# A change to a kernel

A Trainium2 kernel in raw Bass. Each change is traced through the code before it is run; then its result is given, and at the end why.

## The inputs

From the reference program:

~~~python
D_MODEL = 2048
BATCH = 1
SEQ = 256
DEPTH = 1
GLA_HEADS = 4
GLA_DK = 256
GLA_DV = 512
GLA_GATE_RANK = 16
GLA_GATE_TEMP = 16.0
GLA_CHUNK = 64
DSA_HEADS = 16
DSA_HEAD_DIM = 128
IDX_HEADS = 16
IDX_DIM = 64
DSA_TOPK = 256
DSA_QBLOCK = 128
MEM_LEN = 256
XATTN_HEADS = 4
XATTN_HEAD_DIM = D_MODEL // XATTN_HEADS
PEER_HEADS = 8
PEER_NKEYS = 128
PEER_NEXPERTS = PEER_NKEYS * PEER_NKEYS
PEER_KEY_DIM = 256
PEER_HALF = PEER_KEY_DIM // 2
PEER_TOPK = 16
PEER_BLOCK = 64
ROPE_THETA = 10000.0
RMS_EPS = 1e-6
IN_WIDTHS = (
    GLA_HEADS * GLA_DK,
    GLA_HEADS * GLA_DK,
    GLA_HEADS * GLA_DV,
    GLA_HEADS * GLA_DV,
    GLA_GATE_RANK,
    DSA_HEADS * DSA_HEAD_DIM,
    DSA_HEAD_DIM,
    DSA_HEAD_DIM,
    IDX_HEADS * IDX_DIM,
    IDX_DIM,
    IDX_HEADS,
    D_MODEL,
    D_MODEL,
)
IN_DIM = sum(IN_WIDTHS)
kernel_name = "hybrid_gla_dsa_peer_block"
_drawn_inputs = setup_inputs
def setup_inputs(seed: int = 0) -> dict:
    key = jax.random.key(seed)
    ks = jax.random.split(key, 24)
    f32 = jnp.float32
    D = D_MODEL
    L = DEPTH
    def nrm(k, shape, scale):
        return jax.random.normal(k, shape, f32) * scale
    def gain(k, shape):
        return 1.0 + 0.02 * jax.random.normal(k, shape, f32)
    return {
        "x": nrm(ks[0], (BATCH, SEQ, D), 1.0),
        "mem": nrm(ks[1], (BATCH, MEM_LEN, D), 1.0),
        "positions": jnp.broadcast_to(jnp.arange(SEQ, dtype=jnp.int32), (BATCH, SEQ)),
        "norm_mix_g": gain(ks[2], (L, D)),
        "w_in": nrm(ks[3], (L, D, IN_DIM), D ** -0.5),
        "gla_gate_w2": nrm(ks[4], (L, GLA_GATE_RANK, GLA_HEADS * GLA_DK), GLA_GATE_RANK ** -0.5),
        "gla_gate_b": nrm(ks[5], (L, GLA_HEADS * GLA_DK), 0.1),
        "gla_head_norm_g": gain(ks[6], (L, GLA_HEADS, GLA_DV)),
        "w_proj_gla": nrm(ks[7], (L, GLA_HEADS * GLA_DV, D), (GLA_HEADS * GLA_DV) ** -0.5),
        "w_proj_dsa": nrm(ks[8], (L, DSA_HEADS * DSA_HEAD_DIM, D), (DSA_HEADS * DSA_HEAD_DIM) ** -0.5),
        "w_out": nrm(ks[9], (L, D, D), D ** -0.5),
        "norm_x_g": gain(ks[10], (L, D)),
        "norm_mem_g": gain(ks[11], (L, D)),
        "w_xq": nrm(ks[12], (L, D, XATTN_HEADS * XATTN_HEAD_DIM), D ** -0.5),
        "w_xk": nrm(ks[13], (L, D, XATTN_HEADS * XATTN_HEAD_DIM), D ** -0.5),
        "w_xv": nrm(ks[14], (L, D, XATTN_HEADS * XATTN_HEAD_DIM), D ** -0.5),
        "w_xo": nrm(ks[15], (L, XATTN_HEADS * XATTN_HEAD_DIM, D), (XATTN_HEADS * XATTN_HEAD_DIM) ** -0.5),
        "norm_ffn_g": gain(ks[16], (L, D)),
        "peer_wq": nrm(ks[17], (L, D, PEER_HEADS * PEER_KEY_DIM), D ** -0.5),
        "peer_sub_keys": nrm(ks[18], (L, PEER_HEADS, 2, PEER_NKEYS, PEER_HALF), PEER_HALF ** -0.5),
        "peer_u": nrm(ks[19], (L, PEER_NEXPERTS, D), D ** -0.5),
        "peer_v": nrm(ks[20], (L, PEER_NEXPERTS, D), 0.5),
        "norm_final_g": gain(ks[21], (D,)),
    }
def setup_inputs(seed=0):
    import zlib
    import numpy as np
    out = dict(_drawn_inputs(seed))
    spreads = {}
    factors = {'gla_head_norm_g': 2.787,
     'norm_x_g': 4.819,
     'norm_mem_g': 3.886,
     'norm_final_g': 7.622,
     'norm_ffn_g': 5.867}
    for name, (base, spread) in spreads.items():
        noise = np.random.default_rng([zlib.crc32(name.encode()), seed]).standard_normal(out[name].shape)
        drawn = base * np.exp(spread * noise) if base else spread * noise
        out[name] = jnp.asarray(drawn.astype(out[name].dtype))
    for name, factor in factors.items():
        out[name] = (out[name] * factor).astype(out[name].dtype)
    return out
~~~

## The kernel

This version passes the check below. Parts that the changes do not touch are left out, as marked.

~~~python
from contextlib import ExitStack, contextmanager
import numpy as np
import concourse.bass as bass
from concourse import mybir
F32 = mybir.dt.float32
F32R = mybir.dt.float32r
BF16 = mybir.dt.bfloat16
I32 = mybir.dt.int32
U32 = mybir.dt.uint32
ALU = mybir.AluOpType
ACT = mybir.ActivationFunctionType
AX = mybir.AxisListType
P = 128
T = 256
TT = T // P
D = 2048
KT = D // P
CH = 256
UQ = 4
UK = KT // UQ
# ... lines 21 to 23 left out
DSA_H, DH, IDX_H, IDX_D = 16, 128, 16, 64
TOPK = min(256, T // 4)
# ... lines 26 to 32 stand in the diff
EARLY = LATE[0]
# ... lines 34 to 49 stand in the diff
COLS_BY_VECTOR = 3
COLS = 6
ROWS_HELD = 2
MADE_AHEAD = 8
UNITS_A_GROUP = 7
# ... lines 55 to 69 left out
XV = WO + 4
XQ = XV + 4
XO = XQ + 4
PQ = XO + 4
END = PQ + 4
LEVELS = (64, 32, 16, 8, 4, 2, 1)
C_IDENT = 0
C_MASK = P
# ... lines 78 to 106 left out
        self.eng, self.sem, self.apart, self.base, self.n = eng, sem, apart, 0, 0
# ... lines 108 to 111 left out
        for ins in steps:
# ... lines 113 to 137 left out
def hybrid_block(nc, a):
    ctx = ExitStack()
    sems = {}
    def sem(name):
        if name not in sems:
            sems[name] = ctx.enter_context(nc.semaphore(name))
        return sems[name]
    base = (nc.sbuf_base + 63) // 64 * 64
    K = 1024
    def sb(name, shape, at, dt=F32):
        return nc.alloc_sbuf_tensor_at("b_" + name, [P] + list(shape), dt, offset=base + int(at))[:]
    RAW, HI, LO, ACTV, ATTN, HT, SCR, MRG, WRK, SML = (0, 32 * K, 48 * K, 64 * K, 96 * K, 128 * K, 144 * K, 160 * K,
# ... lines 150 to 201 left out
    hN = sb("hN", [TT, D], WRK)
    xnN = sb("xnN", [TT, D], HT)
    skN = sb("skN", [2 * PEER_H, P], MRG)
    skT = sb("skT", [2 * PEER_H, P], MRG + 8 * K)
    qp = sb("qp", [2, 2, T], MRG)
    sims = sb("sims", [GROUPS, 2, NKEYS], SCR)
    R = MRG + 4 * K
    sc2 = sb("sc2", [2, NKEYS], R + K)
# ... lines 210 to 229 stand in the diff
    consts = sb("consts", [C_END], SML)
    s1 = SML + 4 * ((C_END + 7) // 8 * 8)
# ... lines 232 to 242 left out
    turned = sb("turned", [3, T], SML + 4 * C_MASK)
    chosen = sb("chosen", [2, PTOP, PTOP], R + 2 * K)
    idx_all = sb("idx_all", [GROUPS * PTOP], s1 + 9 * K, U32)
# ... lines 246 to 258 left out
    gsum = sb("gsum", [8], s2 + 96)
    stat = sb("stat", [8], s2 + 128)
    gelu = sb("gelu", [PTOP], s2 + 288)
    isel_late = sb("isel_late", [2, PTOP], s2 + 480)
    dots = sb("dots", [EARLY * PTOP], s1 + 10 * K + 64)
# ... lines 264 to 268 left out
    ident = consts[:, C_IDENT:C_IDENT + P]
# ... lines 270 to 273 left out
    bank = [nc.alloc_psum_tensor(f"bank{n}", [P, 512], F32)[:] for n in range(8)]
# ... lines 275 to 279 left out
    units_used = sem("units_used")
    bank_free = [sem(f"bank_free{c}") for c in range(2)]
    def unit(p, c, q=0):
        return 8 * p + 4 * c + q
# ... lines 284 to 300 left out
    def multiply(pe, p, c, hi, lo, tokens_out=False, operand=None, behind=None):
# ... lines 302 to 323 left out
    def multiply_twin(pe, p, c, both, tokens_out=False, before=None, behind={}):
        wait(pe, bank_free[c], p)
        for q in range(UQ):
# ... lines 327 to 331 left out
            for wide in (True, False):
                if not wide and not tokens_out:
                    pe.wait_ge(w_split, unit(p, c, q) + 1)
                for n in range(2):
                    cols = slice(n * P, (n + 1) * P)
                    for k in range(UK):
                        kt = UK * q + k
                        first, last = q == 0 and k == 0, q == UQ - 1 and k == UK - 1
# ... lines 340 to 354 left out
    def evacuating(eng, split, p, evac, last=False):
# ... lines 356 to 381 left out
    def norm_scale(dve, link, tag, src, row, quarters=range(4)):
# ... lines 383 to 396 left out
    def operand_high(act, tag, src, hi):
        for q in range(4):
            if tag in NORMED:
                normed(act, tag, q + 1)
            act.activation(hi[:, 4 * q:4 * q + 4], src[:, 4 * q:4 * q + 4], ACT.Copy).then_inc(sem("operand_high"), 1)
# ... lines 402 to 404 left out
    def operand_low(eng, tag, src, hi, lo, pool=False, quarters=range(4)):
# ... lines 406 to 427 left out
    TURNED = ("x", "mem")
    def turn_in(pe, tag, src, steps=range(8)):
        before = nth(TURNED, tag, 8)
        for j in steps:
            wait(pe, sem("copied_in"), before + j - 3 if j > 3 else 0)
# ... lines 433 to 437 left out
    def copy_in(act, tag, dst, steps=range(8)):
        before = nth(TURNED, tag, 8)
        for j in steps:
# ... lines 441 to 453 stand in the diff
        if o < COLS_KEPT:
            return oct_kept[:, o]
        if o < COLS_KEPT + COLS_ASIDE:
            return oct_aside[:, o - COLS_KEPT]
        o -= COLS_KEPT + COLS_ASIDE
        return oct_ring[:, o] if o < COLS_RINGED else oct_kept[:, o - COLS_RINGED]
    def make_oct_cols(eng, o, done):
        for m in range(UNIT):
            at = P + UNIT * o + m
            ins = eng.tensor_scalar(oct_cols(o)[:, m], consts[:, C_IOTA:], turned[:, 1, at:at + 1], None, ALU.is_equal)
        ins.then_inc(sem(done), 1)
    def places(count, first, grow):
        place, back = [], []
        size = first
        for n in range(count):
            size += n in grow
# ... lines 470 to 477 stand in the diff
        return v_raw[tile_place[n // 2]][:, n % 2 * VCOLS:(n % 2 + 1) * VCOLS]
    def routes_in(g):
        extra = GROUPS - EARLY - 2
# ... lines 481 to 496 stand in the diff
        else:
            with eng.Fori(lo, hi) as i:
                body(i)
    FIRST_DQ, LAST_DQ = 2 * DQ, 2 * GB - 1
# ... lines 501 to 508 stand in the diff
    block = ctx.enter_context(nc.Block())
    @block.sync
    def _(sp):
        apart = Apart(sp, w_split)
        for half in range(2):
            d = slice(half * D // 2, (half + 1) * D // 2)
            sp.dma_start(xN[:, :, d], a["x"][0, :, d].rearrange("(t p) d -> p t d", p=P)).then_inc(sem(f"x_landed{half}"), 16)
        for dst, name, w in ((0, "i_k", IDX_D), (IDX_D, "i_k", IDX_D), (P, "d_k", DH), (2 * P, "d_v", DH), (3 * P, "i_w", IDX_H),
                             (3 * P + IDX_H, "g_low", RANK)):
# ... lines 518 to 521 left out
        def stream(first, lo, hi, w, col=0):
# ... lines 523 to 530 left out
        with sp.Fori(0, GLA_H) as h:
            load_pair(sp, apart, h * 3 + GL, [(w_in, h * DK + COL[n]) for n in ("g_q", "g_k")])
            load_pair(sp, apart, h * 3 + GL + 1, [(w_in, h * DV + COL["g_v"] + c * CH) for c in range(2)])
            load_pair(sp, apart, h * 3 + GL + 2, [(w_in, h * DV + COL["g_r"] + c * CH) for c in range(2)])
# ... lines 535 to 549 stand in the diff
        sp.wait_ge(sem("v_split"), 2 * NKEYS)
        sp.dma_start(gfin, a["norm_final_g"].partition_broadcast(P)).then_inc(sem("final_gain_landed"), 16)
        for t in range(TT):
            for n in range(4):
                sp.wait_ge(sem("out_ready"), 4 * t + n + 1)
                sp.dma_start(a["out"][0, t * P:(t + 1) * P, n * 512:(n + 1) * 512], hN[:, t, n * 512:(n + 1) * 512]
                             ).then_inc(sem("out_stored"), 16)
        sp.wait_ge(sem("out_stored"), 16 * TT * 4)
    @block.gpsimd
    def _(pool):
        apart = Apart(pool, sem("keep_ready"))
        def drop_hidden(out, in_, fill, done):
            pool.affine_select(out=out[:, 0:P], in_=in_[:, 0:P], compare_op=ALU.is_ge, fill=fill, base=0,
                               pattern=[[-1, P]], channel_multiplier=1)
            pool.affine_select(out=out[:, P:3 * P], in_=in_[:, P:3 * P], compare_op=ALU.is_ge, fill=fill, base=P,
                               pattern=[[-1, T]], channel_multiplier=1).then_inc(done, 1)
# ... lines 566 to 579 left out
        for t in range(TT):
            pool.dma_start(xnN[:, t], a["norm_ffn_g"][0].partition_broadcast(P)).then_inc(sem("ffn_gain_landed"), 16)
        u_rows = a["peer_u"][0]
        def gather_rows(g):
            pool.wait_ge(sem("routed"), g + 1)
            for k in range(PTOP):
# ... lines 586 to 628 stand in the diff
        for dst, src in ((gain_rows[G_MIX:G_X], a["norm_mix_g"][0].rearrange("(k p) -> k p", p=P)),
                         (gain_rows[G_X:G_MEM], a["norm_x_g"][0].rearrange("(k p) -> k p", p=P)),
# ... lines 631 to 635 left out
            act.dma_start(dst, src).then_inc(sem("gains_landed"), 16)
# ... lines 637 to 642 left out
        act.activation(stat[:, 0:2], gsum[:, 0:2], ACT.Sqrt, scale=1.0 / D, bias=const(EPSC)).then_inc(sem("x_root"), 1)
        copy_in(act, "x", hT, range(5, 8))
        act.wait_ge(sem("gains_turned"), 1)
        act.activation(gains, bank[7][:, 0:G_ROWS], ACT.Copy).then_inc(sem("gains_ready"), 1)
# ... lines 647 to 651 left out
        def swap_halves(src, w, done):
# ... lines 653 to 655 left out
            ins.then_inc(done, 1)
# ... lines 657 to 664 left out
        act.activation(low_rows, rows[:, :, DH + IDX_H:], ACT.Copy).then_inc(sem("small_copied"), 1)
# ... lines 666 to 718 left out
        def gate_step(first, gate_evac=sigmoid_gate):
# ... lines 720 to 730 left out
        act.activation(ge, ge, ACT.Exp, scale=-1.0).then_inc(sem("gate_exp"), 1)
# ... lines 732 to 838 left out
        for h in range(XH):
            def evac(p, c, h=h):
                multiplied(act, p, c)
                wait(act, sem("cross_scored"), h - 1)
                act.activation(qx[:, h % 2, 2 * c:2 * c + 2], proj[c], ACT.Copy).then_inc(bank_free[c], 1)
# ... lines 844 to 855 left out
        def turned_rows(i):
            for t in range(TT):
                act.wait_ge(sem("rows_turned"), 2 * i + t + 1)
                b = bank[2 + t]
                act.activation(scr[:, 2 * t:2 * t + 2].rearrange("p k t -> p (k t)"), b, ACT.Square,
                               accum_out=gsum[:, 4 * t + i:4 * t + i + 1])
                act.activation(hN[:, t, i * 512:(i + 1) * 512], b, ACT.Copy).then_inc(sem("h_rows"), 1)
# ... lines 863 to 875 left out
        def sims_out(j):
            act.wait_ge(sem("peer_scored"), j + 1)
            i, c = divmod(j, 2)
# ... lines 879 to 887 stand in the diff
            wait(act, sem("peer_scored"), j - 1)
            act.activation(qp[:, c], proj[c], ACT.Copy).then_inc(bank_free[c], 1)
        def peer_high(j, quarters):
            split_high(act, PQ + j // 2, j % 2, quarters)
        def gate_exp(g):
            act.wait_ge(sem("routed"), g + 1)
            act.activation(stat[:, 4:5], cv[:, 0:1], ACT.Copy, scale=-1.0).then_inc(sem("best_negated"), 1)
            act.wait_ge(sem("best_negated"), g + 1)
            act.activation(gates_all[:, g * PTOP:(g + 1) * PTOP], cv, ACT.Exp, bias=stat[:, 4:5],
# ... lines 897 to 904 stand in the diff
                at = UNIT * u + k
# ... lines 906 to 916 stand in the diff
                wait(act, sem("unit_spread"), u - ROWS_HELD + 1)
            apart_hot(distance(row, 0, u), distance(col_at(u), 1, u))
            act.activation(col_at(u), col_at(u), ACT.Relu, scale=-1.0, bias=1.0).then_inc(sem("cols_by_act"), 1)
            apart_hot(act.activation(row_ahead[:, u] if u < MADE_AHEAD else row, row, ACT.Relu, scale=-1.0, bias=1.0))
        def make_unit(u):
            row = row_hot[:, u % ROWS_HELD]
            if u >= MADE_AHEAD:
                mark_unit(u)
            else:
                wait(act, sem("unit_spread"), u - ROWS_HELD + 1)
            src = row_ahead[:, u] if u < MADE_AHEAD else row
            for k in range(UNIT):
                at = UNIT * u + k
# ... lines 930 to 933 left out
        def turn_over(n, tables):
            act.wait_ge(sem("tables_in_bank"), n + 1)
            lo, hi = tables
            act.activation(turned[:, lo:hi, 0:P], bank[0][:, 0:(hi - lo) * P].rearrange("p (n t) -> p n t", n=hi - lo), ACT.Copy
                           ).then_inc(sem("tables_turned"), 1)
            act.wait_ge(sem("tables_turned"), n + 1)
# ... lines 940 to 950 stand in the diff
            act.wait_ge(sem("dotted"), hi)
            return act.activation(w_all[:, lo:hi], dots[:, lo:hi], ACT.Gelu_apprx_tanh)
        def value_high(n):
            act.wait_ge(*landed(v_landed, tile_place, n // 2))
            if n >= 2:
                act.wait_ge(sem("v_high_used"), n - 1)
                act.wait_ge(sem("v_split"), n - 1)
            act.activation(v_hi[:, n % 2], raw_half(n), ACT.Copy).then_inc(sem("v_high"), 1)
# ... lines 959 to 966 stand in the diff
        act.wait_ge(sem("row_summed"), 1)
        act.activation(stat[:, 0:2], stat[:, 0:2], ACT.Sqrt, scale=1.0 / D, bias=const(EPSC)).then_inc(sem("row_root"), 1)
# ... lines 969 to 978 left out
            peer_out(j)
# ... lines 980 to 992 stand in the diff
                for u in range(3, MADE_AHEAD):
                    mark_unit(u)
        expert_gelu(0, PEER_H * PTOP).then_inc(sem("gelu_ready"), 1)
        turn_over(1, (2, 3))
# ... lines 997 to 1009 stand in the diff
        expert_gelu(EARLY * PTOP - 4, EARLY * PTOP).then_inc(sem("gelu_ready"), 1)
        turn_over_octets(3, (2, 3))
        for o in range(OCTETS):
            copy_octet(o)
        act.wait_ge(sem("spread_copied"), UNITS)
        weights_high(0)
        for n in range(STEPS):
            value_high(n)
            if n % PER_BATCH == 2 and n // PER_BATCH + 1 < NKEYS // BATCH:
                weights_high(n // PER_BATCH + 1)
            for m in late_at(n - 2):
# ... lines 1021 to 1029 stand in the diff
    @block.tensor
    def _(pe):
        pe.wait_ge(sem("consts_landed"), 16)
        for half in range(2):
            pe.wait_ge(sem(f"x_landed{half}"), 16)
            turn_in(pe, "x", xN, range(4 * half, 4 * half + 4))
        pe.wait_ge(sem("gains_landed"), 16 * 7)
        pe.transpose(bank[7][:, 0:G_ROWS], gain_rows[0:G_ROWS], ident[0:G_ROWS, 0:G_ROWS]).then_inc(sem("gains_turned"), 1)
# ... lines 1038 to 1133 left out
        def gla_head(h):
# ... lines 1135 to 1160 left out
            for e in range(4):
                b, o = bank[6 + e // 2], (e % 2) * T
                pe.matmul(b[:, o:o + T], vg[:, 0, e * P:(e + 1) * P], attn[:, 0:2], start=True, stop=False,
                          skip_group_check=True)
                mm = pe.matmul(b[:, o + P:o + T], vg[:, 1, e * P:(e + 1) * P], attn[:, 2], start=False, stop=True,
                               skip_group_check=True)
# ... lines 1167 to 1189 left out
        def run(first, lo, hi, both, tokens_out=False):
# ... lines 1191 to 1288 left out
        def turn_tables(n, tables, t, copied):
            wait(pe, sem("spread_copied"), copied)
# ... lines 1291 to 1294 left out
        def spread_unit(u):
            if u >= 2:
                pe.wait_ge(sem("spread_copied"), u - 1)
            pe.wait_ge(sem("cols_by_act"), u + 1)
            pe.wait_ge(sem("rows_by_act"), u + 1)
            for k in range(UNIT):
                mm = pe.matmul(bank[u % 2][:, k:UNIT * P:UNIT], col_at(u)[:, k], row_hot[:, u % ROWS_HELD, k], start=True,
                               stop=True)
# ... lines 1303 to 1324 stand in the diff
            for n in range(4 * BATCH):
                if n % PER_BATCH == 0:
# ... lines 1327 to 1341 stand in the diff
        pe.wait_ge(sem("routed"), PEER_H)
        turn_tables(0, (isel_all[:, 0], isel_all[:, 1]), 0, 0)
# ... lines 1344 to 1347 left out
        for u in range(HALF):
            spread_unit(u)
        pe.wait_ge(sem("weights_ready"), 2)
# ... lines 1351 to 1365 stand in the diff
        link = Chain(dve, sem("vector_step"), Apart(dve, sem("ones_ready")))
        dve.memset(ones, 1.0).then_inc(sem("ones_ready"), 1)
        for half in range(2):
            dve.wait_ge(sem(f"x_landed{half}"), 16)
# ... lines 1370 to 1401 left out
        def rope(src, n, cos_t, sin_t, out, done, bank_done=None):
# ... lines 1403 to 1407 left out
            dve.tensor_tensor(out, rot[:, 0:n], swap[:, 0:n], ALU.add).then_inc(done, 1)
# ... lines 1409 to 1511 left out
        link(dve.scalar_tensor_tensor(out=gz.rearrange(flat), in0=gz.rearrange(flat), scalar=0.0, in1=ge.rearrange(flat),
                                      op0=ALU.min, op1=ALU.subtract))
# ... lines 1514 to 1521 left out
        def gla_head(h):
# ... lines 1523 to 1540 left out
            def levels_added(lo, hi):
                for lev in range(lo, hi):
# ... lines 1543 to 1548 left out
                    src = b[:, 0:T].rearrange("p (b i) -> p b i", b=2)
# ... lines 1550 to 1623 left out
        def values_out(p, c):
            at = (2 * (p - XV) + c) * CH
# ... lines 1626 to 1672 left out
            evacuating(dve, split_low, XO + i, lambda p, c, i=i: residual_added(p, c, i))
            residual_low(dve, i)
# ... lines 1675 to 1682 stand in the diff
                 *[dve.match_replace(rest, v[:, 0:8], src, TAKEN) for v, i, src, rest in rows])
            step(*[dve.max(v[:, 8:16], rest) for v, i, src, rest in rows])
            step(*[dve.max_index(i[:, 8:16], v[:, 8:16], rest) for v, i, src, rest in rows])
# ... lines 1686 to 1688 left out
        def route(g, between=lambda: None):
# ... lines 1690 to 1693 left out
            at = slice(g * PTOP, (g + 1) * PTOP)
# ... lines 1695 to 1707 left out
            dve.scalar_tensor_tensor(out=idx_all[:, at], in0=isel[:, 0], scalar=float(NKEYS), in1=isel[:, 1],
                                     op0=ALU.mult, op1=ALU.add).then_inc(sem("routed"), 1)
        def normalize(lo, hi):
            dve.wait_ge(sem("gate_exped"), hi)
            link(dve.reciprocal(gate_parts[:, lo:hi], gate_sums[:, lo:hi]))
            gates = gates_all[:, lo * PTOP:hi * PTOP].rearrange("p (g k) -> p g k", k=PTOP)
# ... lines 1714 to 1721 stand in the diff
            def next_dot():
# ... lines 1723 to 1731 left out
            if g == 0:
                dve.wait_ge(sem("sims_ready"), PEER_H)
# ... lines 1734 to 1737 left out
        def weigh(lo, hi):
            dve.wait_ge(sem("gelu_ready"), 1 if lo == 0 else 2)
            at, twice = slice(lo * PTOP, hi * PTOP), slice(lo * PTOP + EARLY_PAIRS, hi * PTOP + EARLY_PAIRS)
            if lo > 0:
                dve.tensor_tensor(w_all[:, twice], w_all[:, at], gates_all[:, at], ALU.mult)
            dve.tensor_tensor(w_all[:, at], w_all[:, at], gates_all[:, at], ALU.mult).then_inc(sem("weights_ready"), 1)
        def weigh_late(g):
            dve.wait_ge(sem("gelu_ready"), g - EARLY + 3)
# ... lines 1746 to 1752 stand in the diff
                                        turned[:, 2, at:at + 1], ALU.is_equal, ALU.mult)
            ins.then_inc(sem("rows_by_vector"), 1)
        def value_low(n):
            dve.wait_ge(sem("v_high"), n + 1)
            if n == 2:
                dve.wait_ge(sem("seeded"), 2)
            if n >= 4:
                dve.wait_ge(sem("v_used"), n - 3)
# ... lines 1761 to 1768 stand in the diff
            if kind == 1 and k == 0:
                weigh_late(g)
# ... lines 1771 to 1787 stand in the diff
            steps = 0
# ... lines 1789 to 1797 left out
        dve.tensor_reduce(stat[:, 0:2], gsum.rearrange("p (t n) -> p t n", t=TT), AX.X, ALU.add).then_inc(sem("row_summed"), 1)
# ... lines 1799 to 1801 left out
        dve.reciprocal(stat[:, 2:4], stat[:, 0:2]).then_inc(sem("row_scaled"), 1)
# ... lines 1803 to 1812 left out
        done = 0
# ... lines 1814 to 1834 left out
        for n in range(STEPS):
            if n % PER_BATCH == 3 and n // PER_BATCH + 1 < NKEYS // BATCH:
                weights_low(n // PER_BATCH + 1)
# ... lines 1838 to 1856 stand in the diff
GLA_PER = 8
# ... lines 1858 to 1871 left out
~~~

## The check

Each version is built for the chip and then run in the instruction-level simulator with its race detector on. The run must end, and the outputs must be finite and agree with the reference within bounds. A version can fail by a data race, a semaphore race, a deadlock, NaN or inf, wrong values, a read of memory that it has not written, or a refusal by the build. The simulator fills memory that was never written with NaN and refuses most reads of bytes that still belong to an earlier tile.

## Change 1, to the kernel above

~~~diff
--- before.py
+++ after.py
@@ -26,7 +26,8 @@
 XH, XD = 4, D // 4
 PEER_H, NKEYS, PTOP = 8, 128, 16
 GROUPS = TT * PEER_H
-RING = 8
+RING = 6
+RING_IN_QUERIES = 4
 BATCH = 2
 VCOLS = D // 2
 LATE = tuple(range(GROUPS - 4, GROUPS))
@@ -34,16 +35,16 @@
 STEPS = 2 * NKEYS
 PER_BATCH = 2 * BATCH
 LATE_ROWS = 2 * PTOP * len(LATE)
-LATE_ALONE = (1, 6, 11, 16, 21, 26, 31)
-LATE_PAIRED = (33, 36, 38, 41, 43, 46, 48, 51, 53, 56, 58)
-TILES_GROW = {48: 24}
-ROWS_GROW = {len(LATE_ALONE): 8, 18: 16, 19: 16}
+LATE_FROM = 2
+LATE_SPAN = STEPS - 10
+ROWS_GROW = {16: 8, 19: 16, 20: 16}
 UNIT = 4
-UNITS = T // UNIT
-HALF = UNITS // 2
+SHARED = P // 2
+HALF = P // UNIT
+OCTETS = SHARED // UNIT
+UNITS = HALF + OCTETS
 EARLY_PAIRS = (EARLY - PEER_H) * PTOP
 assert 2 * EARLY_PAIRS == P
-OCTETS = HALF // 2
 COLS_KEPT = 4
 COLS_ASIDE = 4
 COLS_RINGED = 6
@@ -210,20 +211,25 @@
     cand = sb("cand", [PTOP, PTOP], R + 2 * K)
     cand2 = sb("cand2", [PTOP, PTOP], R + 3 * K)
     u_ring = sb("u_ring", [RING, D], ACTV)
-    spread = sb("spread", [TT, NKEYS, P], RAW)
-    late_row = [sb(f"late_row{n}", [D], at) for n, at in enumerate((SML + 4 * C_MASK, RAW, RAW + 72 * K, RAW + 8 * K))]
-    late_sum = sb("late_sum", [D], RAW + 64 * K)
+    xn_late = sb("xn_late", [D], RAW + 120 * K)
+    spread = sb("spread", [NKEYS, P], RAW)
+    spread_shared = sb("spread_shared", [NKEYS, SHARED], RAW + 64 * K)
+    late_row = [sb(f"late_row{n}", [D], at) for n, at in enumerate((RAW + 96 * K, RAW + 112 * K, SML + 4 * C_MASK, RAW, RAW + 8 * K,
+                                                                   RAW + 64 * K))]
+    folded = sb("folded", [D], RAW + 96 * K)
+    squared = sb("squared", [D], SCR + 8 * K)
     row_hot = sb("row_hot", [ROWS_HELD, UNIT, NKEYS], MRG)
     row_ahead = sb("row_ahead", [MADE_AHEAD, UNIT, NKEYS], SCR, BF16)
-    col_ahead = [sb(f"col_ahead{n}", [UNIT, NKEYS], WRK + (8 + 2 * n) * K) for n in range(MADE_AHEAD - 4)]
+    col_ahead = [sb(f"col_ahead{n}", [UNIT, NKEYS], RAW + (112 + 2 * n) * K) for n in range(MADE_AHEAD - 4)]
     col_ring = sb("col_ring", [COLS, UNIT, NKEYS], MRG + 4 * K)
     oct_rows = sb("oct_rows", [ROWS_HELD, UNIT, NKEYS], MRG)
     oct_kept = sb("oct_kept", [COLS_KEPT, UNIT, NKEYS], SCR)
     oct_aside = sb("oct_aside", [COLS_ASIDE, UNIT, NKEYS], HT)
     oct_ring = sb("oct_ring", [COLS_RINGED, UNIT, NKEYS], MRG + 4 * K)
-    e_hi = sb("e_hi", [2, BATCH, T], MRG, F32R)
-    e_lo = sb("e_lo", [2, BATCH, T], MRG + 4 * K, F32R)
-    v_raw = [sb(f"v_raw{n}", [D], at) for n, at in enumerate((HT, WRK + 8 * K, MRG + 8 * K, RAW + 80 * K))]
+    e_parts = sb("e_parts", [2, BATCH, 3 * P], MRG, F32R)
+    E_HI, E_LO, E_SHARED = slice(0, P), slice(P, 2 * P), slice(2 * P, 3 * P)
+    E_SHARED_HI, E_SHARED_LO = slice(2 * P, 2 * P + SHARED), slice(2 * P + SHARED, 3 * P)
+    v_raw = [sb(f"v_raw{n}", [D], at) for n, at in enumerate((HT + 8 * K, RAW + 104 * K, HT, MRG + 8 * K))]
     v_hi = sb("v_hi", [2, VCOLS], SCR, F32R)
     v_lo = [sb(f"v_lo{n}", [VCOLS], at, F32R) for n, at in enumerate((SCR + 8 * K, SCR + 12 * K, WRK, WRK + 4 * K))]
     gfin = sb("gfin", [D], HT)
@@ -441,13 +447,13 @@
             act.wait_ge(sem("turned_in"), before + j + 1)
             act.activation(dst[:, 2 * j:2 * j + 2], bank[2 + j % 4].rearrange("p (k t) -> p k t", k=2),
                            ACT.Copy).then_inc(sem("copied_in"), 1)
-    def row_place_of(g, k):
-        return k % (RING // 2) if g == 0 else k % RING
-    def row_landed(g, k):
-        s = row_place_of(g, k)
-        if g == 0:
-            return u_landed[s], 16 * (k // (RING // 2) + 1)
-        return u_landed[s], 16 * ((PTOP // (RING // 2) if s < RING // 2 else 0) + (g - 1) * 2 + k // RING + 1)
+    FIRST_WIDE = PTOP + RING_IN_QUERIES
+    row_slot = [n % RING_IN_QUERIES if n < FIRST_WIDE else (n - FIRST_WIDE + RING_IN_QUERIES) % RING for n in range(EARLY * PTOP)]
+    def row_landed(n):
+        return u_landed[row_slot[n]], 16 * row_slot[:n + 1].count(row_slot[n])
+    def row_before(n):
+        same = [m for m in range(n) if row_slot[m] == row_slot[n]]
+        return same[-1] if same else None
     def col_at(u):
         return col_ahead[u - 4] if 4 <= u < MADE_AHEAD else col_ring[:, 2 + u % (COLS - 2)]
     def oct_cols(o):
@@ -470,8 +476,8 @@
             place.append(n if n < first else size - 1 if n in grow else place[n - size])
             back.append(size)
         return place, back
-    tile_place, tile_back = places(NKEYS, 3, TILES_GROW)
-    row_place, row_back = places(LATE_ROWS, 1, ROWS_GROW)
+    tile_place, tile_back = places(NKEYS, 4, {})
+    row_place, row_back = places(LATE_ROWS, 3, ROWS_GROW)
     def landed(sems, place, n):
         return sems[place[n]], 16 * place[:n + 1].count(place[n])
     def raw_half(n):
@@ -481,16 +487,12 @@
         if extra == 0 or g < 3:
             return [r for r in (g + 2,) if r < GROUPS]
         return list(range(g + 2, g + 3 + extra)) if g == 3 else [r for r in (g + 2 + extra,) if r < GROUPS]
-    def weights_of(b, x):
-        return x[:, b % 2].rearrange("p i (a t) -> p i a t", a=TT), spread[:, :, b * BATCH:(b + 1) * BATCH].rearrange(
-            "p a i t -> p i a t")
+    def weights_of(b):
+        keys, e = slice(b * BATCH, (b + 1) * BATCH), e_parts[:, b % 2]
+        return ((spread[:, keys], e[:, :, E_HI], e[:, :, E_LO]),
+                (spread_shared[:, keys], e[:, :, E_SHARED_HI], e[:, :, E_SHARED_LO]))
     def late_at(n):
-        ahead = LATE_ALONE + LATE_PAIRED
-        first, rest = ahead[-1] + 2, LATE_ROWS - len(ahead)
-        span = STEPS - 2 * PER_BATCH - 2 - first
-        if n < first:
-            return [ahead.index(n)] if n in ahead else []
-        return [m for m in range(len(ahead), LATE_ROWS) if first + span * (m - len(ahead)) // rest == n]
+        return [m for m in range(LATE_ROWS) if LATE_FROM + LATE_SPAN * m // LATE_ROWS == n]
     def over(eng, lo, hi, body):
         if hi - lo == 1:
             body(lo)
@@ -501,8 +503,8 @@
     def chunk_in(s, lo, hi):
         return not isinstance(s, int) or lo <= s <= hi
     u_landed = [sem(f"u_landed{s}") for s in range(RING)]
-    v_landed = [sem(f"v_landed{s}") for s in range(4)]
-    late_landed = [sem(f"late_landed{s}") for s in range(4)]
+    v_landed = [sem(f"v_landed{s}") for s in range(len(v_raw))]
+    late_landed = [sem(f"late_landed{s}") for s in range(len(late_row))]
     w_in = a["w_in"][0]
     def square(name):
         return a[name][0]
@@ -535,15 +537,14 @@
         gated(GA, "gate_a", square("w_proj_gla"))
         for first, name in ((XK, "w_xk"), (WO, "w_out"), (XV, "w_xv"), (XQ, "w_xq"), (XO, "w_xo"), (PQ, "peer_wq")):
             stream(first, 0, 4, square(name))
-        sp.wait_ge(sem("unit_spread"), HALF + 2 * (COLS_KEPT + COLS_ASIDE))
-        sp.wait_ge(sem("seeded"), 1)
+        sp.wait_ge(sem("dotted"), EARLY * PTOP)
         v_rows = a["peer_v"][0]
         for j in range(NKEYS):
             if j == 2:
+                sp.wait_ge(sem("unit_spread"), HALF + COLS_KEPT + COLS_ASIDE)
+            if j == 3:
                 sp.wait_ge(sem("unit_spread"), UNITS)
-            if j in TILES_GROW:
-                sp.wait_ge(sem("e_split"), TILES_GROW[j])
-            elif j >= 3:
+            if j >= 4:
                 sp.wait_ge(sem("v_split"), 2 * (j - tile_back[j]) + 2)
             where, count = landed(v_landed, tile_place, j)
             sp.dma_start(v_raw[tile_place[j]], v_rows[j * P:(j + 1) * P]).then_inc(where, 16)
@@ -586,43 +587,48 @@
                 at = g * PTOP + k
                 if at == 0:
                     pool.wait_ge(units_used, unit(PQ, 0))
-                if at == PTOP + RING // 2:
+                if at == FIRST_WIDE:
                     pool.wait_ge(units_used, unit(END, 0))
-                if g == 0 and k >= RING // 2 or g == 1 and k < RING // 2:
-                    pool.wait_ge(sem("dotted"), at - RING // 2 + 1)
-                elif g > 1 or g == 1 and k >= RING:
-                    pool.wait_ge(sem("dotted"), at - RING + 1)
-                s = row_place_of(g, k)
+                before = row_before(at)
+                if before is not None:
+                    pool.wait_ge(sem("dotted"), before + 1)
+                s = row_slot[at]
                 pool.indirect_dma_start(u_ring[:, s], None, u_rows,
                                         bass.IndirectOffsetOnAxis(ap=idx_all[:, at:at + 1], axis=0)
                                         ).then_inc(u_landed[s], 16)
+        def late_rows(lo, hi):
+            pool.wait_ge(sem("dotted"), EARLY * PTOP)
+            for m in range(lo, hi):
+                g, kind, k = LATE[m // (2 * PTOP)], m // PTOP % 2, m % PTOP
+                if m in ROWS_GROW:
+                    pool.wait_ge(sem("e_split"), ROWS_GROW[m])
+                elif m >= 3:
+                    pool.wait_ge(sem("late_used"), m - row_back[m] + 1)
+                where, count = landed(late_landed, row_place, m)
+                pool.indirect_dma_start(late_row[row_place[m]], None, (u_rows, a["peer_v"][0])[kind],
+                                        bass.IndirectOffsetOnAxis(ap=idx_all[:, g * PTOP + k:g * PTOP + k + 1], axis=0)
+                                        ).then_inc(where, 16)
         def pool_cols():
             pool.wait_ge(sem("tables_turned"), 3)
+            pool.wait_ge(sem("seeded"), 1)
             pool.wait_ge(sem("unit_spread"), MADE_AHEAD)
             pool.wait_ge(sem("dotted"), EARLY * PTOP - 4)
             for o in range(COLS_BY_VECTOR, OCTETS):
                 if o == COLS_KEPT + COLS_ASIDE:
+                    late_rows(0, 2)
                     pool.wait_ge(sem("unit_spread"), HALF)
                     pool.wait_ge(sem("routed"), GROUPS)
                 if o >= COLS_KEPT + COLS_ASIDE + COLS_RINGED:
-                    pool.wait_ge(sem("unit_spread"), HALF + 2 * (o - COLS_KEPT - COLS_ASIDE - COLS_RINGED + 1))
+                    pool.wait_ge(sem("unit_spread"), HALF + o - COLS_KEPT - COLS_ASIDE - COLS_RINGED + 1)
                 make_oct_cols(pool, o, "cols_by_pool")
         for g in range(EARLY):
             gather_rows(g)
         pool_cols()
+        pool.memset(hN[0:SHARED, 1], 0.0).then_inc(sem("late_cleared"), 1)
         pool.wait_ge(sem("rows_by_vector"), OCTETS)
         pool.wait_ge(sem("cols_by_pool"), OCTETS - COLS_BY_VECTOR)
         pool.wait_ge(sem("gate_exped"), GROUPS)
-        for m in range(LATE_ROWS):
-            g, kind, k = LATE[m // (2 * PTOP)], m // PTOP % 2, m % PTOP
-            if m in ROWS_GROW:
-                pool.wait_ge(sem("e_split"), ROWS_GROW[m])
-            elif m >= 1:
-                pool.wait_ge(sem("late_used"), m - row_back[m] + 1)
-            where, count = landed(late_landed, row_place, m)
-            pool.indirect_dma_start(late_row[row_place[m]], None, (u_rows, a["peer_v"][0])[kind],
-                                    bass.IndirectOffsetOnAxis(ap=idx_all[:, g * PTOP + k:g * PTOP + k + 1], axis=0)
-                                    ).then_inc(where, 16)
+        late_rows(2, LATE_ROWS)
     @block.scalar
     def _(act):
         act.dma_start(consts, a["consts"]).then_inc(sem("consts_landed"), 16)
@@ -879,9 +885,18 @@
             if j == 0:
                 act.wait_ge(sem("row_scaled"), 1)
             view = bank[2 + c].rearrange("p (s t n) -> p s t n", s=2, t=TT)
-            for t in range(TT):
-                ins = act.activation(sims[:, t * PEER_H + j], view[:, :, t], ACT.Copy, scale=stat[:, 2 + t:3 + t])
+            act.activation(sims[:, j], view[:, :, 0], ACT.Copy, scale=stat[:, 2:3])
+            for n in range(2):
+                src, dst = slice(n * SHARED, (n + 1) * SHARED), slice(c * SHARED, (c + 1) * SHARED)
+                ins = act.activation(sims[dst, PEER_H + 4 * n + i], view[src, :, 1], ACT.Copy, scale=stat[src, 3:4])
             ins.then_inc(sem("sims_ready"), 1)
+        def pack_rows():
+            act.wait_ge(units_used, unit(END, 0))
+            act.wait_ge(sem("rows_normed"), 1)
+            for n in range(2):
+                act.activation(xn_late[n * SHARED:(n + 1) * SHARED], xnN[SHARED:P, 1], ACT.Copy).then_inc(sem("rows_packed"), 1)
+            act.wait_ge(sem("rows_packed"), 2)
+            act.activation(xnN[SHARED:P, 1], xnN[0:SHARED, 1], ACT.Copy).then_inc(sem("rows_packed"), 1)
         def peer_out(j):
             i, c = divmod(j, 2)
             multiplied(act, PQ + i, c)
@@ -897,8 +912,7 @@
                            accum_out=gate_sums[:, g:g + 1]).then_inc(sem("gate_exped"), 1)
         def copy_unit(u):
             act.wait_ge(sem("unit_spread"), u + 1)
-            t, at = divmod(UNIT * u, P)
-            act.activation(spread[:, t, :, at:at + UNIT], bank[u % 2].rearrange("p (i t) -> p i t", t=UNIT), ACT.Copy).then_inc(sem("spread_copied"), 1)
+            act.activation(spread[:, :, UNIT * u:UNIT * (u + 1)], bank[u % 2].rearrange("p (i t) -> p i t", t=UNIT), ACT.Copy).then_inc(sem("spread_copied"), 1)
         apart_hot = Chain(act, sem("hot_step"), Apart(act, sem("consts_landed")))
         def distance(out, table, u):
             for k in range(UNIT):
@@ -906,11 +920,9 @@
                 ins = act.activation(out[:, k], consts[:, C_IOTA:], ACT.Abs, scale=-1.0, bias=turned[:, table, at:at + 1])
             return ins
         def copy_octet(o):
-            act.wait_ge(sem("unit_spread"), HALF + 2 * o + 2)
-            for h in range(2):
-                at = 2 * UNIT * o + UNIT * h
-                act.activation(spread[:, 1, :, at:at + UNIT], bank[2 * (o % 2) + h].rearrange("p (i t) -> p i t", t=UNIT), ACT.Copy
-                               ).then_inc(sem("spread_copied"), 1)
+            act.wait_ge(sem("unit_spread"), HALF + o + 1)
+            act.activation(spread_shared[:, :, UNIT * o:UNIT * (o + 1)], bank[2 + o % 2].rearrange("p (i t) -> p i t", t=UNIT),
+                           ACT.Copy).then_inc(sem("spread_copied"), 1)
         def mark_unit(u):
             row = row_hot[:, u % ROWS_HELD]
             if u >= MADE_AHEAD:
@@ -940,11 +952,10 @@
         def turn_over_octets(n, tables):
             act.wait_ge(sem("tables_in_bank"), n + 1)
             lo, hi = tables
-            view = bank[0][:, 0:(hi - lo) * P].rearrange("p (n o h m) -> p n o h m", n=hi - lo, h=2, m=UNIT)
+            view = bank[0][:, 0:(hi - lo) * P].rearrange("p (n t) -> p n t", n=hi - lo)
             for h in range(2):
-                part = slice(h * EARLY_PAIRS, (h + 1) * EARLY_PAIRS)
-                ins = act.activation(turned[part, lo:hi, P:P + P // 2].rearrange("p n (o m) -> p n o m", m=UNIT),
-                                     view[part, :, :, h], ACT.Copy)
+                part = slice(h * SHARED, (h + 1) * SHARED)
+                ins = act.activation(turned[part, lo:hi, P:P + SHARED], view[part, :, part], ACT.Copy)
             ins.then_inc(sem("tables_turned"), 1)
             act.wait_ge(sem("tables_turned"), n + 1)
         def expert_gelu(lo, hi):
@@ -959,8 +970,9 @@
         def weights_high(b):
             if b >= 2:
                 act.wait_ge(sem("v_used"), PER_BATCH * (b - 1))
-            hi, w = weights_of(b, e_hi)
-            act.activation(hi, w, ACT.Copy).then_inc(sem("e_high"), 1)
+            for w, hi, lo in weights_of(b):
+                ins = act.activation(hi, w, ACT.Copy)
+            ins.then_inc(sem("e_high"), 1)
         peer_high(1, (0,))
         turned_rows(3)
         peer_high(1, (1, 2))
@@ -980,13 +992,13 @@
         sims_out(6)
         peer_out(7)
         sims_out(7)
+        pack_rows()
         for g in range(8):
             for r in routes_in(g):
                 gate_exp(r)
             if g == 5:
                 act.wait_ge(sem("routed"), PEER_H)
                 turn_over(0, (0, 2))
-                act.wait_ge(sem("seeded"), 1)
                 for u in range(3):
                     mark_unit(u)
             if g == 6:
@@ -997,13 +1009,13 @@
         turn_over_octets(2, (0, 2))
         made = 0
         for g in range(8, EARLY):
-            for u in range(made, min(made + (MADE_AHEAD + 4 if g == 8 else UNITS_A_GROUP), UNITS // 2)):
+            for u in range(made, min(made + (MADE_AHEAD + 4 if g == 8 else UNITS_A_GROUP), HALF)):
                 make_unit(u)
                 made = u + 1
             if g < EARLY - 1:
                 for r in routes_in(g):
                     gate_exp(r)
-        copy_unit(UNITS // 2 - 1)
+        copy_unit(HALF - 1)
         for r in routes_in(EARLY - 1):
             gate_exp(r)
         expert_gelu(PEER_H * PTOP, EARLY * PTOP - 4)
@@ -1021,9 +1033,15 @@
                 if m % (2 * PTOP) == PTOP - 1:
                     act.wait_ge(sem("late_used"), m + 1)
                     act.activation(gelu, dots[:, 0:PTOP], ACT.Gelu_apprx_tanh).then_inc(sem("gelu_ready"), 1)
-        for n in (0, 1, 4, 5, 2, 3, 6):
-            act.wait_ge(sem("v_used"), 2 * NKEYS - 1 + n % 4 // 2)
-            ins = act.activation(hN[:, n // 4, n % 4 * 512:(n % 4 + 1) * 512], bank[n], ACT.Square, accum_out=gsum[:, n:n + 1])
+            if n == STEPS - 4:
+                act.wait_ge(sem("late_used"), LATE_ROWS)
+                act.activation(folded[SHARED:P], hN[0:SHARED, 1], ACT.Copy).then_inc(sem("late_folded"), 1)
+        for n in range(4):
+            act.wait_ge(sem("v_used"), 2 * NKEYS - 1 + n // 2)
+            act.activation(folded[0:SHARED, n * 512:(n + 1) * 512], bank[4 + n][SHARED:P], ACT.Copy).then_inc(sem("low_folded"), 1)
+            if n % 2:
+                for m in (n - 1, n):
+                    ins = act.activation(hN[:, 0, m * 512:(m + 1) * 512], bank[m], ACT.Square, accum_out=gsum[:, m:m + 1])
         ins.then_inc(sem("out_squares"), 1)
         act.wait_ge(sem("out_summed"), 1)
         act.activation(stat[:, 6:8], stat[:, 6:8], ACT.Sqrt, scale=1.0 / D, bias=eps).then_inc(sem("out_root"), 1)
@@ -1303,22 +1321,20 @@
             mm.then_inc(sem("unit_spread"), 1)
         def spread_octet(o):
             if o >= 2:
-                pe.wait_ge(sem("spread_copied"), HALF + 2 * (o - 1))
+                pe.wait_ge(sem("spread_copied"), HALF + o - 1)
             if o < COLS_BY_VECTOR:
                 pe.wait_ge(sem("cols_by_vector"), o + 1)
             else:
                 pe.wait_ge(sem("cols_by_pool"), o + 1 - COLS_BY_VECTOR)
             pe.wait_ge(sem("rows_by_vector"), o + 1)
             for m in range(UNIT):
-                for h in range(2):
-                    part = slice(h * EARLY_PAIRS, (h + 1) * EARLY_PAIRS)
-                    mm = pe.matmul(bank[2 * (o % 2) + h][:, m:UNIT * P:UNIT], oct_cols(o)[part, m],
-                                   oct_rows[part, o % ROWS_HELD, m], start=True, stop=True)
-                    if m == UNIT - 1:
-                        mm.then_inc(sem("unit_spread"), 1)
+                mm = pe.matmul(bank[2 + o % 2][:, m:UNIT * P:UNIT], oct_cols(o)[:, m], oct_rows[:, o % ROWS_HELD, m], start=True,
+                               stop=True)
+            mm.then_inc(sem("unit_spread"), 1)
         def seed(banks):
             for n in banks:
-                mm = pe.matmul(bank[n], ident, hN[:, n // 4, n % 4 * 512:(n % 4 + 1) * 512], start=True, stop=False,
+                part = slice(0, P if n < 4 else SHARED)
+                mm = pe.matmul(bank[n], ident[part], hN[part, n // 4, n % 4 * 512:(n % 4 + 1) * 512], start=True, stop=False,
                                skip_group_check=True)
             return mm
         def values(b, last=False):
@@ -1327,15 +1343,15 @@
                     pe.wait_ge(sem("e_split"), b * 2 + n // PER_BATCH + 1)
                 pe.wait_ge(sem("v_high"), b * 4 * BATCH + n + 1)
                 slot, i, v = n // (2 * BATCH), n // 2 % BATCH, n % 2
-                for parts, x, done in (((e_hi, e_lo), v_hi[:, v], "v_high_used"), ((e_hi,), v_lo[n % 4], "v_used")):
+                for parts, x, done in (((E_HI, E_LO, E_SHARED), v_hi[:, v], "v_high_used"),
+                                       ((E_SHARED, E_HI), v_lo[n % 4], "v_used")):
                     if done == "v_used":
                         pe.wait_ge(sem("v_split"), b * 4 * BATCH + n + 1)
-                    for t in range(TT):
-                        for e in parts:
-                            for m in range(2):
-                                mm = pe.matmul(bank[4 * t + 2 * v + m], e[:, slot, i, t * P:(t + 1) * P],
-                                               x[:, m * 512:(m + 1) * 512], start=False,
-                                               stop=(last and n >= 4 * BATCH - 2 and done == "v_used"), skip_group_check=True)
+                    for e in parts:
+                        for m in range(2):
+                            mm = pe.matmul(bank[(4 if e is E_SHARED else 0) + 2 * v + m], e_parts[:, slot, i, e],
+                                           x[:, m * 512:(m + 1) * 512], start=False,
+                                           stop=(last and n >= 4 * BATCH - 2 and done == "v_used"), skip_group_check=True)
                     mm.then_inc(sem(done), 1)
         pe.wait_ge(sem("sims_ready"), PEER_H)
         seed(range(4, 8)).then_inc(sem("seeded"), 1)
@@ -1351,15 +1367,12 @@
         turn_tables(3, (w_all,), 1, HALF)
         for o in range(OCTETS):
             spread_octet(o)
-        pe.wait_ge(sem("spread_copied"), UNITS - 2)
-        seed(range(2))
+            if o == 1:
+                seed(range(2))
         pe.wait_ge(sem("spread_copied"), UNITS)
         seed(range(2, 4)).then_inc(sem("seeded"), 1)
         with pe.Fori(0, NKEYS // (2 * BATCH) - 1) as b:
             values(b)
-        pe.wait_ge(sem("late_used"), LATE_ROWS)
-        for n in range(4):
-            pe.matmul(bank[4 + n], ident, late_sum[:, n * 512:(n + 1) * 512], start=False, stop=False, skip_group_check=True)
         values(NKEYS // (2 * BATCH) - 1, last=True)
     @block.vector
     def _(dve):
@@ -1675,8 +1688,12 @@
         def norm_rows(t):
             if t == 0:
                 dve.wait_ge(sem("ffn_gain_landed"), 16 * TT)
-            link(dve.scalar_tensor_tensor(out=xnN[:, t], in0=hN[:, t], scalar=stat[:, 2 + t:3 + t], in1=xnN[:, t], op0=ALU.mult,
-                                          op1=ALU.mult))
+            ins = dve.scalar_tensor_tensor(out=xnN[:, t], in0=hN[:, t], scalar=stat[:, 2 + t:3 + t], in1=xnN[:, t], op0=ALU.mult,
+                                           op1=ALU.mult)
+            if t == 0:
+                link(ins)
+            else:
+                ins.then_inc(sem("rows_normed"), 1)
         def top16(step, *rows):
             step(*[dve.max(v[:, 0:8], src) for v, i, src, rest in rows])
             step(*[dve.max_index(i[:, 0:8], v[:, 0:8], src) for v, i, src, rest in rows],
@@ -1714,8 +1731,10 @@
             parts = gate_parts[:, lo:hi].unsqueeze(2).broadcast_to([P, hi - lo, PTOP])
             link(dve.tensor_tensor(gates, gates, parts, ALU.mult))
         def dot_row(g, k):
-            dve.wait_ge(*row_landed(g, k))
-            u = u_ring[:, row_place_of(g, k)]
+            if g == PEER_H and k == 0:
+                dve.wait_ge(sem("rows_packed"), 3)
+            dve.wait_ge(*row_landed(g * PTOP + k))
+            u = u_ring[:, row_slot[g * PTOP + k]]
             dve.tensor_tensor_reduce(u, u, xnN[:, g // PEER_H], 1.0, 0.0, ALU.mult, ALU.add, dots[:, g * PTOP + k:g * PTOP + k + 1]
                                      ).then_inc(sem("dotted"), 1)
         def group(g, k=0):
@@ -1746,7 +1765,7 @@
             at = slice(g * PTOP, (g + 1) * PTOP)
             dve.tensor_tensor(w_all[:, at], gelu, gates_all[:, at], ALU.mult).then_inc(sem("weights_ready"), 1)
         def mark_octet_rows(o):
-            dve.wait_ge(sem("unit_spread"), HALF + 2 * max(0, o - ROWS_HELD + 1))
+            dve.wait_ge(sem("unit_spread"), HALF + max(0, o - ROWS_HELD + 1))
             for m in range(UNIT):
                 at = P + UNIT * o + m
                 ins = dve.tensor_scalar(oct_rows[:, o % ROWS_HELD, m], consts[:, C_IOTA:], turned[:, 0, at:at + 1],
@@ -1761,8 +1780,9 @@
             dve.tensor_tensor(v_lo[n % 4], raw_half(n), v_hi[:, n % 2].bitcast(F32), ALU.subtract).then_inc(sem("v_split"), 1)
         def weights_low(b):
             dve.wait_ge(sem("e_high"), b + 1)
-            hi, w = weights_of(b, e_hi)
-            dve.tensor_tensor(weights_of(b, e_lo)[0], w, hi.bitcast(F32), ALU.subtract).then_inc(sem("e_split"), 1)
+            for w, hi, lo in weights_of(b):
+                ins = dve.tensor_tensor(lo, w, hi.bitcast(F32), ALU.subtract)
+            ins.then_inc(sem("e_split"), 1)
         def late_step(m):
             g, kind, k = LATE[m // (2 * PTOP)], m // PTOP % 2, m % PTOP
             row = late_row[row_place[m]]
@@ -1771,17 +1791,15 @@
                 dve.wait_ge(sem("weights_ready"), g - EARLY + 3)
             dve.wait_ge(*landed(late_landed, row_place, m))
             if kind == 0:
-                dve.tensor_tensor_reduce(row, row, xnN[:, 1], 1.0, 0.0, ALU.mult, ALU.add, dots[:, k:k + 1]
+                dve.tensor_tensor_reduce(row, row, xn_late, 1.0, 0.0, ALU.mult, ALU.add, dots[:, k:k + 1]
                                          ).then_inc(sem("late_used"), 1)
                 return
             w = w_all[:, g * PTOP + k:g * PTOP + k + 1]
             dve.wait_ge(sem("late_used"), m)
             if m == PTOP:
-                dve.wait_ge(sem("e_split"), 8)
-                dve.tensor_scalar(late_sum, row, w, None, ALU.mult).then_inc(sem("late_used"), 1)
-            else:
-                dve.scalar_tensor_tensor(out=late_sum, in0=row, scalar=w, in1=late_sum, op0=ALU.mult, op1=ALU.add
-                                         ).then_inc(sem("late_used"), 1)
+                dve.wait_ge(sem("late_cleared"), 1)
+            dve.scalar_tensor_tensor(out=hN[:, 1], in0=row, scalar=w, in1=hN[:, 1], op0=ALU.mult, op1=ALU.add
+                                     ).then_inc(sem("late_used"), 1)
         def peer_low(n):
             split_low(dve, PQ + n // 8, n // 4 % 2, (n % 4,))
         def route_over(g, n, at):
@@ -1838,19 +1856,29 @@
             value_low(n)
             for m in late_at(n):
                 late_step(m)
-        dve.wait_ge(sem("v_used"), 2 * NKEYS)
-        link(dve.tensor_copy(hN[:, 1, 3 * 512:], bank[7]))
-        link(dve.tensor_tensor_reduce(hN[:, 1, 3 * 512:], hN[:, 1, 3 * 512:], hN[:, 1, 3 * 512:], 1.0, 0.0, ALU.mult, ALU.add,
-                                      gsum[:, 7:8]))
+        dve.wait_ge(sem("late_folded"), 1)
+        link(dve.tensor_tensor(hN[SHARED:P, 1], hN[SHARED:P, 1], folded[SHARED:P], ALU.add))
+        for half in range(2):
+            dve.wait_ge(sem("low_folded"), 2 * half + 2)
+            for n in (2 * half, 2 * half + 1):
+                c = slice(n * 512, (n + 1) * 512)
+                ins = dve.tensor_tensor(hN[0:SHARED, 1, c], folded[0:SHARED, c], bank[4 + n][0:SHARED], ALU.add)
+            link(ins)
+            c = slice(half * D // 2, (half + 1) * D // 2)
+            ins = dve.tensor_tensor_reduce(squared[:, c], hN[:, 1, c], hN[:, 1, c], 1.0, 0.0, ALU.mult, ALU.add,
+                                           gsum[:, 4 + half:5 + half])
+        link(ins)
         dve.wait_ge(sem("out_squares"), 1)
-        dve.tensor_reduce(stat[:, 6:8], gsum.rearrange("p (t n) -> p t n", t=TT), AX.X, ALU.add).then_inc(sem("out_summed"), 1)
+        dve.tensor_reduce(stat[:, 6:7], gsum[:, 0:4], AX.X, ALU.add)
+        dve.tensor_reduce(stat[:, 7:8], gsum[:, 4:6], AX.X, ALU.add).then_inc(sem("out_summed"), 1)
         dve.wait_ge(sem("out_root"), 1)
         link(dve.reciprocal(stat[:, 0:2], stat[:, 6:8]))
         dve.wait_ge(sem("final_gain_landed"), 16)
         for t in range(TT):
             for n in range(4):
                 c = slice(n * 512, (n + 1) * 512)
-                dve.scalar_tensor_tensor(out=hN[:, t, c], in0=bank[4 * t + n], scalar=stat[:, t:t + 1], in1=gfin[:, c],
+                dve.scalar_tensor_tensor(out=hN[:, t, c], in0=(hN[:, 1, c] if t else bank[n]), scalar=stat[:, t:t + 1],
+                                         in1=gfin[:, c],
                                          op0=ALU.mult, op1=ALU.mult).then_inc(sem("out_ready"), 1)
     ctx.close()
 DSA_PER = 14
~~~

### Trace

1. Hunks in order.
 - Constants: RING 8→6 with a 4-slot start. LATE_ALONE, LATE_PAIRED and TILES_GROW go; LATE_FROM=2 and LATE_SPAN=STEPS-10 come in; ROWS_GROW becomes {16: 8, 19: 16, 20: 16}; SHARED=64, HALF=32, OCTETS=16, UNITS=48.
 - Buffers: xn_late, spread (64K), spread_shared (32K), six late_row, folded, squared, col_ahead at RAW+112K, e_parts, v_raw moved.
 - Helpers: row_slot, row_landed, row_before, places, weights_of, late_at.
 - Sync: waits before the v tiles.
 - Pool: gather waits, late_rows split in two, memset of hN[0:64, 1].
 - Scalar: sims packing, pack_rows, copy_unit, copy_octet, turn_over_octets, weights_high, tail folding.
 - Tensor: spread_octet banks 2 and 3, seed, values, late_sum matmuls removed.
 - Vector: norm_rows, dot_row, mark_octet_rows, weights_low, late_step, tail.

2. u_ring slots. For n<20 the slot is n%4; n=20 gives 4, 21 gives 5, 22 gives 0, and the last, n=191, gives (191-20+4)%6=1. Reuse waits `dotted >= before + 1`, so at n=22 the earlier user of slot 0 is n=16 and the wait is 17. Slots 4 and 5 cover RAW+96K to 112K and open only after `units_used, unit(END, 0)`. row_landed counts the same list. The ring closes.

3. Token packing. Sims of group 8+4n+i, partitions c*64.., hold tokens 64n.. of the second tile. Groups 8 to 11 are therefore tokens 0-63 twice, and groups 12 to 15 are tokens 64-127 twice. pack_rows copies xnN[64:128, 1] to both halves of xn_late, waits `rows_packed, 2`, then overwrites the high half with the low. The dot of group 8 waits `rows_packed, 3`. The rows each group needs are present.

4. Is idx_all of group 12 written before late_rows(0, 2), which precedes `routed, GROUPS`? `routes_in(8)` gives group 12, and late_rows waits `dotted, EARLY * PTOP`, which the last dot of group 11 meets. VectorE is strict FIFO in the Trainium skill's account of engine queues, so that increment follows route 12. The lines that call route in each group are left out; routes_in itself is printed.

5. First late places. late_row0 at RAW+96K is u_ring slot 4, free after dotted 192. late_row1 at RAW+112K..120K covers the four col_ahead blocks, read by units 4 to 7; pool_cols already waited `unit_spread, MADE_AHEAD`. late_row2 over the masks comes after all octet rows and pool columns. These have ordering.

6. Grown late places, for bytes. spread has 128*4=512 B per key, so late_row3 (RAW, 8K) is keys 0-15, eight batches: e_split 8 matches. late_row4 is keys 16-31: e_split 16 matches. late_row5 at RAW+64K is 8K of 256 B keys, 32 keys: e_split 16 matches. As memory the waits are right.

7. Places run by hand. Rows 0-15 use m%3. m=16 gets place 3; 17→place[13]=1, 18→place[14]=2; m=19 grows to place 4; m=20 to place 5; 21→place[15]=0. The waits `late_used, m - row_back[m] + 1` name the last user each time: for m=17 it is 14, and row 13 is done by then.

8. Can e_split reach those values before Vector needs the rows? LATE has 4 groups, LATE_ROWS = 2*16*4 = 128, STEPS=256, LATE_SPAN=246. late_at puts m at n = 2 + 246*m//128:
 - m=0 at n=2;
 - m=16: 3936//128=30, n=32;
 - m=19: 4674//128=36, n=38;
 - m=20: 4920//128=38, n=40;
 - m=127: 31242//128=244, n=246.

9. e_split is incremented only in weights_low, once per call (`ins.then_inc(sem("e_split"), 1)`). The loop calls it when `n % PER_BATCH == 3`, with PER_BATCH=4 and b=n//4+1. With batch 0 done before the loop, n=3 gives batch 1 and total 2; n=27 gives batch 7 and total 8; n=35 gives batch 9 and total 10; n=59 gives batch 15 and total 16. The tensor's wait `e_split, b * 2 + n // PER_BATCH + 1` confirms one per batch. The line starting batch 0 is left out, but the tensor needs it before its first step.

10. m=16: pool waits e_split 8, reached at n=27; Vector asks for it at n=32. That one passes.

11. m=19: pool runs `if m in ROWS_GROW: pool.wait_ge(sem("e_split"), ROWS_GROW[m])`, which is 16, and then issues the gather into place 4. Vector, in its own order, does `value_low(38)` and `late_step(19)`, which waits `landed(late_landed, row_place, 19)`. That is late_landed4 >= 16, and only m=19's DMA can supply it. At that point e_split is 10. The next increment is at n=39, behind this wait, and the sixteenth is at n=59. Pool waits on Vector and Vector waits on pool.

12. Could another source break the cycle? Scalar's weights_high raises e_high, not e_split, and place 4's semaphore has no earlier DMA because place 4 first appears at m=19. The old schedule had m=18 and 19 after step `ahead[-1] + 2` = 60, just past n=59, and m=7 at n=33; its value of 16 fitted that schedule. The new late_at spreads evenly from n=2 and the value stayed. Nothing releases the pair.

13. Places met earlier.
 - seed(range(2)) after octet 1: bank 0's table copies precede `rows_by_vector`, and copy_unit's reads precede turn_tables(3), which waits spread_copied HALF. Octets now use banks 2 and 3.
 - hN[0:64, 1] is cleared after `seeded, 1`, when seed(4..7) has read it.
 - v_raw0 (HT+8K, xnN's second half) and v_raw1 (RAW+104K) come after dotted 192; v_raw2 over oct_aside waits unit_spread 40; v_raw3 waits 48.
 - e_parts takes 2*2*384*4=6K at MRG, under v_raw3 at MRG+8K.
 No earlier fault shows.

14. Tail: folded waits late_used 128, and squared's first half lies on v_lo0, last read at n=252, before v_used 255. It is not reached.

15. The forecast is a hang on every schedule: Vector should stop at step 38 on late row 19, pool on e_split 16 with the count at 10. Any value or race question in the tail would come after it.

Verdict before the run: it deadlocks (chance of passing: 3 in 100).

### Result

The version deadlocked.

~~~text
DeadlockException: Deadlock detected!
simulate(): machine quiescent with 14 timeline(s) still parked — deadlock:
  Core 0: DVE waits for PL, PL waits for DVE.
  The program has branches, so an instruction said to be still to come may never run.
  Core 0: DVE is stuck at I-20061 (EventSemaphore, just before kernel.py:1801): late_landed4 (Sem127) is 0 and must be >= 16. PL I-2687 (DMACopy, kernel.py:608) would add 16, but comes 1 instruction after I-2686, where PL is stuck; 18 more instructions would add to it.
  Core 0: PL is stuck at I-2686 (RegisterMove, just before kernel.py:608): e_split (Sem159) is 10 and must be >= 16. DVE I-20065 (TensorTensor, kernel.py:1784) would add 1, but comes 3 instructions after I-20061, where DVE is stuck; 53 more instructions would add to it.
  Core 0: ACT is stuck at I-6030 (Activation, kernel.py:969): v_split (Sem134) is 39 and must be >= 40. DVE I-20068 (TensorTensor, kernel.py:1780) would add 1, but comes 5 instructions after I-20061, where DVE is stuck; 216 more instructions wo
~~~

## Trying a fix

Step 11 found this: `late_landed4` 0 of 16 is row 19's gather, and `e_split` 10 of 16 is what holds pool before it. ACT's `v_split` 39 of 40 merely follows. Row 20 repeats the slip; memory needs the 16, so both rows must come later.

~~~diff
--- before.py
+++ after.py
@@ -38,5 +38,5 @@
 LATE_FROM = 2
 LATE_SPAN = STEPS - 10
-ROWS_GROW = {16: 8, 19: 16, 20: 16}
+ROWS_GROW = {16: 8, 32: 16, 33: 16}
 UNIT = 4
 SHARED = P // 2
~~~

Row 32 falls at step 63 and row 33 at 65, past step 59 where `e_split` reaches 16, so pool's wait is met. `places` then cycles four places through row 31 and six from row 33; row 34 takes place 3 from row 28 and waits `late_used` 29, which fits. The memory waits stay. The main risk is the tail, which has not run: `folded`, `squared` and the sums of the packed tokens. Chance of passing: 85 in 100.

The patched version passed the check.

The run confirms that the cycle over `e_split` is gone and that the tail ends with correct values; the patched version was not run on a chip. The patch cures the fault: the waits for 16 stay and guard the same bytes. It gives up some gathering ahead, as rows 19 to 31 share four places. By the printed order, rows 30 and 31 would serve too, since row 30 falls at step 59, after `weights_low(15)`.

## Why change 1 failed

The rule that decides the case comes from the code and the message: when each of two in-order engines waits for an increment that stands behind the other's wait, neither moves, so a chip would hang too (not run). Before the change, the rows that waited for the sixteenth `e_split` came at steps 60 and 61, behind the `weights_low` call that raises it; only that placing protected the wait.

The trace in hindsight. Right cause, decided by steps 8 to 11. One detail of step 12 is false: the old row 18 stood at step 60 itself, not after it, and row 19 at step 61. Both are past step 59, so the conclusion holds. The 18 further gathers in the message are rows 25, 31, ..., 127, which also use place 4; they stand behind pool's wait, so none of them can release Vector. Step 4 rests on left-out lines for the order of routes, and step 9 on an unprinted call for batch 0, which the reported 10 confirms. The patched version's pass supports steps 13 and 14 on the early overlaps and the tail, in the simulator only.

To carry over. When a schedule that spreads work over loop steps is changed, recompute, for each count that the producer waits for and the consumer's own engine raises, whether that engine reaches the count before the step at which it needs the producer's work.
